# A change to a kernel

A Trainium2 kernel in raw Bass. Each change is traced through the code before it is run; then its result is given, and at the end why.

## The inputs

From the reference program:

~~~python
D_MODEL = 1024
BATCH = 1
SEQ = 256
DEPTH = 2
CHUNK = 64
Q_BLOCK = 128
EPS = 1e-6
N_A_LAYERS = DEPTH // 2
N_B_LAYERS = DEPTH - N_A_LAYERS
A_HEADS = 6
A_HEAD_DIM = 128
A_WIDTH = A_HEADS * A_HEAD_DIM
CONV_K = 4
B_HEADS = 6
QK_NOPE = 128
QK_ROPE = 64
V_HEAD = 128
Q_LORA = 256
KV_LORA = 256
B_WIDTH = B_HEADS * V_HEAD
ROPE_THETA = 10000.0
N_MEM = 256
MEM_HEADS = 4
MEM_HEAD_DIM = 64
MEM_WIDTH = MEM_HEADS * MEM_HEAD_DIM
D_FF = 2816
MIX_WIDTH = A_WIDTH + MEM_WIDTH
A_IN = 4 * A_WIDTH + 2 * A_HEADS + MEM_WIDTH
B_IN = Q_LORA + MEM_WIDTH
DEPTH_2 = 1
SSM_EXPAND = 2
SSM_D_INNER = SSM_EXPAND * D_MODEL
SSM_HEAD_DIM = 64
SSM_HEADS = SSM_D_INNER // SSM_HEAD_DIM
SSM_GROUPS = 8
SSM_HEADS_PER_GROUP = SSM_HEADS // SSM_GROUPS
SSM_STATE = 128
SSM_CONV = 4
SSM_CHUNK = 128
SSM_CONV_DIM = SSM_D_INNER + 2 * SSM_GROUPS * SSM_STATE
ATT_HEADS = 8
ATT_HEAD_DIM = 128
ATT_WIDTH = ATT_HEADS * ATT_HEAD_DIM
MOBA_BLOCK = 256
MOBA_TOPK = 3
N_BRANCHES = 2
LN_EPS = 1e-5
def setup_inputs(seed=0):
    out = dict(first_inputs(seed))
    for name, value in second_inputs(seed + 1).items():
        if name != "x":
            out[name + "_2"] = value
    for name, value in third_inputs(seed + 2).items():
        if name != "x":
            out[name + "_3"] = value
    return out
def setup_inputs(seed=0):
    import zlib
    import numpy as np
    out = dict(_drawn_inputs(seed))
    spreads = {}
    factors = {'mem_norm': 7.171,
     'b_q_norm': 6.995,
     'kv_in_norm': 4.39,
     'kv_lat_norm': 4.418,
     'ffn_norm_3': 6.903,
     'mix_norm_3': 22.776,
     'b_scale_3': 3.243}
    for name, (base, spread) in spreads.items():
        noise = np.random.default_rng([zlib.crc32(name.encode()), seed]).standard_normal(out[name].shape)
        drawn = base * np.exp(spread * noise) if base else spread * noise
        out[name] = __import__('jax').numpy.asarray(drawn.astype(out[name].dtype))
    for name, factor in factors.items():
        out[name] = (out[name] * factor).astype(out[name].dtype)
    return out
~~~

## The kernel

This version passes the check below. Parts that the changes do not touch are left out, as marked.

~~~python
from contextlib import ExitStack, contextmanager
import numpy as np
import concourse.bass as bass
from concourse import mybir
F32 = mybir.dt.float32
F32R = mybir.dt.float32r
I32 = mybir.dt.int32
ALU = mybir.AluOpType
ACT = mybir.ActivationFunctionType
AX_X = mybir.AxisListType.X
P = 128
D = 1024
# ... lines 13 to 24 left out
NH = 6
DK = 128
MEM = 256
MH, MD = 4, 64
ROPE = 64
LAT = 256
GRP = 8
HPG = 4
SH = GRP * HPG
# ... lines 34 to 40 left out
for _name, _cols in (("ident", P), ("ones", P), ("epsilon", 2), ("tri64", P), ("same64", P), ("upper64", P), ("tri128", P),
# ... lines 42 to 46 left out
def shape_constants():
# ... lines 48 to 53 left out
    put("ident", j == i)
# ... lines 55 to 79 left out
    def up(self, by=1):
        self.sent += by
        return self.sem, by
class Core:
    def __init__(self, nc, ctx, A):
        self.nc, self.ctx, self.A = nc, ctx, A
# ... lines 86 to 95 left out
        self.acc = ctx.enter_context(nc.psum_tensor("acc", [P, 4, 512], F32))
# ... lines 97 to 100 left out
        self.params = self.sb("params", [P, 4 * P])
        self.head_rows = self.sb("ssm_rows", [P, 3, SH])
        self.landed = [self.lasting(f"weights_landed_{s}") for s in range(SLOTS)]
        self.rounded = ctx.enter_context(nc.semaphore("weights_rounded"))
        self.split = ctx.enter_context(nc.semaphore("weights_split"))
# ... lines 106 to 109 left out
        self.turned, self.fed_hi, self.fed = (self.lasting("input_" + s) for s in ("turned", "rounded", "split"))
# ... lines 111 to 126 left out
    def c(self, name):
        a, b = CONSTS[name]
        return self.const[:, a:b]
    def count_of(self, name):
        if name not in self.semaphores:
            self.semaphores[name] = Count(self.ctx.enter_context(self.nc.semaphore(name)))
        return self.semaphores[name]
# ... lines 134 to 152 left out
    def rows(self, w, r0, kc):
# ... lines 154 to 159 left out
        _, kc, cols, _ = self.items[n]
        return self.raw[:, n % SLOTS, 0:kc * cols]
    def item(self, n):
        _, kc, cols, _ = self.items[n]
        return [w[:, n % SLOTS, 0:kc * cols].rearrange("p (k n) -> p k n", k=kc) for w in (self.wh, self.wl)]
    def load_weights(self, sp, upto=None):
        while self.issued < min(len(self.items), self.taken + SLOTS if upto is None else upto):
# ... lines 167 to 171 left out
            for cols, src in parts:
                sp.dma_start(self.raw_item(n).rearrange("p (k n) -> p k n", k=kc)[:, :, cols], src).then_inc(*landed.up(16))
# ... lines 174 to 211 left out
    def project(self, pe, n, out, pair, before=None):
# ... lines 213 to 323 left out
class Feed:
    def __init__(self, K, src, order, gain=None, norm=False, row=False):
        self.K, self.src, self.order, self.gain, self.norm, self.row = K, src, order, gain, norm, row
        self.turns_left = 4
    def begin(self, ready, late=False):
        K = self.K
        self.late = late
        self.ready = ready
        self.n, K.feeds = K.feeds, K.feeds + 1
# ... lines 333 to 339 left out
    def turn(self, pe, i):
        K = self.K
# ... lines 342 to 345 left out
        for c in range(4):
            at = half * 512 + c * P
            last = K.nc.tensor.transpose(self.bank(i)[:, c * P:(c + 1) * P], self.src[:, t, at:at + P], K.c("ident"))
        last.then_inc(*K.turned.up())
        self.turns_left -= 1
    def round_quarter(self, act, i):
        K, nc = self.K, self.K.nc
        t, half = self.order[i]
        act.wait_ge(*K.turned(4 * self.n + i + 1))
# ... lines 355 to 365 left out
        K, nc = self.K, self.K.nc
# ... lines 367 to 379 left out
    def square_rows(self, act):
        K, nc = self.K, self.K.nc
        if self.norm:
            for t in range(NT):
# ... lines 384 to 386 left out
                nc.scalar.activation(junk, self.src[:, t, :], ACT.Square, accum_out=K.root[:, t:t + 1])\
# ... lines 388 to 391 left out
    def invert_root(self, dve):
        K, nc = self.K, self.K.nc
# ... lines 394 to 398 left out
        if self.row:
            nc.vector.tensor_tensor(K.diag[:, :, :], K.c("ident").unsqueeze(1).to_broadcast([P, NT, P]),
# ... lines 401 to 407 left out
        K = self.K
# ... lines 409 to 412 left out
        K = self.K
# ... lines 414 to 430 left out
    def scalar_part(self, act):
        pass
    def vector_part(self, dve):
        pass
class FeedTail:
    early = True
    def __init__(self, K, feed):
        self.K, self.feed, self.order = K, feed, feed.order
    def begin(self):
        K = self.K
# ... lines 441 to 443 left out
    def reserve(self, e):
        pass
    def sync_part(self, sp):
        pass
    def scalar_part(self, act):
        K, feed = self.K, self.feed
# ... lines 450 to 457 left out
        K, feed = self.K, self.feed
# ... lines 459 to 469 left out
class NormTail:
    early = False
    order = BY_TOKENS
    def __init__(self, K, feed, gain, bias=None, first_tokens=False):
        self.K, self.feed, self.rows = K, feed, [v for v in (gain, bias) if v is not None]
# ... lines 475 to 478 left out
        K = self.K
# ... lines 480 to 484 left out
    def sync_part(self, sp):
        K = self.K
# ... lines 487 to 489 left out
        for i, row in enumerate(self.rows):
# ... lines 491 to 493 left out
        K, nc, feed = self.K, self.K.nc, self.feed
# ... lines 495 to 506 left out
    def vector_part(self, dve, last_item, alpha, scale_of):
        K, nc, feed = self.K, self.K.nc, self.feed
# ... lines 509 to 513 left out
        def norm(t):
# ... lines 515 to 523 left out
            if t == 0:
                dve.wait_ge(*K.rows_loaded(self.loaded_at + 16 * len(self.rows)))
# ... lines 526 to 558 left out
class Input:
    def __init__(self, K, src, chunks=DC, pair=None):
        self.K, self.src, self.chunks = K, src, chunks
        self.hi, self.lo = pair or (K.hi, K.lo)
        self.before = 0
        self.rounded, self.split = K.count_of("source_rounded"), K.count_of("source_split")
    def round_chunk(self, act, c):
        if c == 0:
            self.before = self.rounded.sent
        self.K.nc.scalar.activation(self.hi[:, c % DC, :], self.src[:, c, :], ACT.Copy).then_inc(*self.rounded.up())
    def split_chunk(self, dve, c):
        dve.wait_ge(*self.rounded(self.before + c + 1))
        self.K.nc.vector.tensor_tensor(self.lo[:, c % DC, :], self.src[:, c, :], self.hi[:, c % DC, :].bitcast(F32),
# ... lines 572 to 574 left out
            self.round_chunk(act, c)
    def vector_part(self, dve):
        for c in range(min(self.chunks, DC)):
            self.split_chunk(dve, c)
    def before_chunk(self, pe, k):
        pe.wait_ge(*self.split(k + 1))
    def sum_row(self, pe):
        pass
    def copy_row(self, act):
        pass
    def await_row(self, dve):
        pass
def plan_ffn(K, gate, up, g0, u0, down, gain, between=None):
    for s in range(NF):
        for k0 in (0, 4):
            K.halves(gate, up, g0 + s * FSTEP, u0 + s * FSTEP, k0, gain)
        if between:
            between(s)
        if s:
            K.rows(down, (s - 1) * FSTEP, 2)
    K.rows(down, (NF - 1) * FSTEP, 2)
def plan_rows(K, w):
    for r in range(0, w.shape[0], 2 * P):
        K.rows(w, r, 2)
def plan_columns(K, w, c0, n, gain=None):
    for c in range(c0, c0 + n, FSTEP):
        K.columns(w, c, min(FSTEP, c0 + n - c), w.shape[0] // P, gain)
# ... lines 602 to 615 stand in the diff
        groups.append((names, v.rearrange("n (c p) -> (n c) p", p=P)))
    K.g, pieces, at = {}, [], 0
    for names, v in groups:
        n = v.shape[0]
        for i, name in enumerate(names):
            K.g[name] = K.params[:, at + i * n // len(names):at + (i + 1) * n // len(names)]
        done = 0
        while done < n:
            k = min(n - done, P - (at + done) % P)
            pieces.append(((at + done) // P, (at + done) % P, k, v[done:done + k, :]))
# ... lines 626 to 637 stand in the diff
            for t in range(NT):
                sp.dma_start(K.x[:, t, :], A["x"][0, t * P:(t + 1) * P, :]).then_inc(*x_loaded[t].up(16))
            K.load_weights(sp)
            sp.dma_start(K.const[:, split_at:], A["consts"][:, split_at:]).then_inc(*K.constants_loaded.up(16))
            for i, row in enumerate((A["a_log_2"], A["dt_bias_2"], A["d_skip_2"])):
                sp.dma_start(K.head_rows[:, i, :], row.rearrange("(a h) -> a h", a=1).to_broadcast([P, SH]))\
                    .then_inc(*K.constants_loaded.up(16))
# ... lines 645 to 652 stand in the diff
            K.round_weights(act, 2)
            feed.square_rows(act)
            K.round_weights(act, LEAD)
# ... lines 656 to 673 stand in the diff
            K.split_weights(dve, LEAD)
def rms_norm(K, src, dst, gain, chunks=DC, squares=None):
    nc = K.nc
    squared, summed, rooted, inverse, normed = (K.count_of("norm_" + s) for s in
                                                ("squared", "summed", "rooted", "inverse", "normed"))
    sq = K.h if squares is None else squares
    with ExitStack() as e, K.stage() as (block, _):
        wide_root = e.enter_context(K.fresh("wide_root", [P, 2, T], F32))
        @block.sync
        def _(sp):
            K.load_weights(sp)
        @block.scalar
        def _(act):
            for c in range(0, chunks, 2):
                nc.scalar.activation(sq[:, c:c + 2, :], src[:, c:c + 2, :], ACT.Square).then_inc(*squared.up())
            act.wait_ge(*summed(1))
            nc.scalar.activation(wide_root[:, 0, :], K.acc[:, 0, 0:T], ACT.Sqrt, bias=K.c("epsilon")[:, 0:1],
                                 scale=1.0 / (chunks * P)).then_inc(*rooted.up())
        @block.tensor
        def _(pe):
            for c in range(chunks):
                pe.wait_ge(*squared(c // 2 + 1))
                last = nc.tensor.matmul(K.acc[:, 0, 0:T], K.c("ones"), sq[:, c, :], start=(c == 0), stop=(c == chunks - 1))
            last.then_inc(*summed.up())
        @block.vector
        def _(dve):
            dve.wait_ge(*rooted(1))
            nc.vector.reciprocal(wide_root[:, 1, :], wide_root[:, 0, :]).then_inc(*inverse.up())
            dve.wait_ge(*inverse(1))
            for c in range(chunks):
                nc.vector.scalar_tensor_tensor(out=dst[:, c, :], in0=src[:, c, :], scalar=gain[:, c:c + 1],
                                               in1=wide_root[:, 1, :], op0=ALU.mult, op1=ALU.mult).then_inc(*normed.up())
def ffn(K, feed, tail, alpha=1.0, join=True, keys=None):
# ... lines 707 to 853 left out
def project_out(K, src, chunks, tail, alpha=1.0, inp=None):
    nc, passed = K.nc, inp
    inp = inp or Input(K, src, chunks=chunks)
    items = chunks // 2
    with ExitStack() as e, K.stage(items, join=passed is not None) as (block, n0):
# ... lines 859 to 902 left out
def project_features(K, src, chunks, dst, pair=None):
    nc = K.nc
    added = K.count_of("output_added")
    inp = Input(K, src, chunks=chunks, pair=pair)
# ... lines 907 to 942 left out
    with K.stage(join=True) as (block, _):
# ... lines 944 to 949 left out
def attend(K, heads, terms, v_of, out_of, scale, mask=None, width=P):
    nc = K.nc
    scored, scaled, maxed, negated, exped, inverse, normed, turned, turned_copied, mixed, copied = (
        K.count_of("attention_" + s) for s in ("scored", "scaled", "maxed", "negated", "exped", "inverse",
                                             "normed", "turned", "turned_copied", "mixed", "copied"))
    with ExitStack() as e:
# ... lines 956 to 959 left out
        rows = lambda h: slice(64 * (h % 2), 64 * (h % 2) + 64) if width == 64 else slice(0, P)
        with K.stage() as (block, _):
# ... lines 962 to 965 left out
            def _(pe):
# ... lines 967 to 977 left out
                for h in range(heads + 1):
                    if h + 2 < heads:
                        scores(h + 2)
                    if h < heads:
# ... lines 982 to 984 left out
                        for t in range(NT):
                            for kt in range(NT):
                                last = nc.tensor.transpose(K.work[:, 2 + h % 2, kt * T + t * P:kt * T + (t + 1) * P],
                                                           p_[:, h % 2, t, kt * P:(kt + 1) * P], K.c("ident"))
                        last.then_inc(*turned.up())
                    if h >= 1:
                        g = h - 1
                        pe.wait_ge(*turned_copied(g + 1))
                        if g >= 2:
                            pe.wait_ge(*copied(g - 1))
                        for kt in range(NT):
                            last = nc.tensor.matmul(K.acc[rows(g), g % 2, 0:T], v_of(g, kt), pT[:, g % 2, kt, :],
# ... lines 997 to 999 left out
            def _(dve):
                for h in range(heads + 3):
# ... lines 1002 to 1026 left out
                    if h >= 3:
                        g = h - 3
                        dve.wait_ge(*mixed(g + 1))
                        nc.vector.tensor_copy(out_of(g), K.acc[rows(g), g % 2, 0:T]).then_inc(*copied.up())
            @block.scalar
            def _(act):
                for h in range(heads + 1):
                    if h < heads:
                        act.wait_ge(*negated(h + 1))
                        if h >= 2:
                            act.wait_ge(*turned(h - 1))
# ... lines 1038 to 1041 left out
                    if h >= 1:
                        g = h - 1
                        act.wait_ge(*turned(g + 1))
# ... lines 1045 to 1048 left out
def group_norm(K, src, groups, per, scale_width, floor, combine, scratch, squares):
# ... lines 1050 to 1052 left out
    pairs, columns = groups // 2, groups * NT
    with ExitStack() as e:
        sq, diag = squares, scratch
        col = e.enter_context(K.fresh("norm_columns", [P, 2, columns], F32))
        bank = lambda g: K.work[:, g % 4, :].rearrange("p (a t) -> p a t", a=2)
        steps = len(combine(0, bank(0)))
        with K.stage() as (block, _):
# ... lines 1060 to 1063 left out
            def _(act):
                for g in range(pairs):
                    if g >= 2:
                        act.wait_ge(*summed(g - 1))
                    nc.scalar.activation(sq[:, g % 2, :, :], src[:, 2 * g * per:2 * (g + 1) * per, :], ACT.Square)\
                        .then_inc(*squared.up())
                act.wait_ge(*averaged(1))
                nc.scalar.activation(col[:, 0, :], col[:, 0, :], ACT.Sqrt).then_inc(*rooted.up())
# ... lines 1072 to 1089 left out
            def _(dve):
                def make_diagonals(g):
                    if g >= 2:
                        dve.wait_ge(*rowed(g - 1))
                    nc.vector.tensor_tensor(
                        diag[:, g % 2, :, :], K.c("ident").unsqueeze(1).to_broadcast([P, 2 * NT, P]),
                        col[:, 1, 2 * NT * g:2 * NT * (g + 1)].unsqueeze(2).to_broadcast([P, 2 * NT, P]), ALU.mult)\
                        .then_inc(*spread.up())
                dve.wait_ge(*summed(pairs))
                nc.vector.scalar_tensor_tensor(out=col[:, 0, :], in0=K.acc[:, 0, 0:columns], scalar=1.0 / scale_width, in1=floor,
                                               op0=ALU.mult, op1=ALU.add).then_inc(*averaged.up())
                dve.wait_ge(*rooted(1))
                nc.vector.reciprocal(col[:, 1, :], col[:, 0, :]).then_inc(*inverse.up())
# ... lines 1103 to 1111 left out
def delta_mixer(K, feed):
    nc, A = K.nc, K.A
    N = NH * NT
    with ExitStack() as e:
# ... lines 1116 to 1140 left out
        def row(col):
            return col.unsqueeze(2).to_broadcast([P, N, P])
# ... lines 1143 to 1147 left out
        loaded, emptied = K.count_of("inputs_loaded"), K.count_of("projection_scaled")
# ... lines 1149 to 1154 left out
        turned, copied = K.count_of("transposed"), K.count_of("copied")
        prod = products
        with K.stage(11, join=True) as (block, n0):
            bank = lambda i: K.work[:, i % 3, :]
            two = lambda b: b.rearrange("p (m t) -> p m t", m=2)
            rstd = lambda rows, m: K.rstd[0:rows, 0:T].unsqueeze(1).to_broadcast([rows, m, T])
# ... lines 1161 to 1165 left out
            def _(pe):
# ... lines 1167 to 1178 left out
                def turn(j):
                    if j:
                        pe.wait_ge(*copied(j))
                    src = qkv[:, NH:2 * NH, :] if j < 3 else qkv[:, 2 * NH:3 * NH, :]
                    for i in range(4):
                        hh, t = 2 * (j % 3) + i // 2, i % 2
                        last = nc.tensor.transpose(K.acc[:, 3, i * P:(i + 1) * P], src[:, hh, t * P:(t + 1) * P], K.c("ident"))
                    last.then_inc(*turned.up())
# ... lines 1187 to 1201 left out
                for t in range(NT):
                    last = nc.tensor.transpose(K.work[:, 3, 2 * NH * t:2 * NH * (t + 1)], baT[:, 0, t * P:(t + 1) * P],
                                               K.c("ident")[0:2 * NH, 0:2 * NH])
# ... lines 1205 to 1237 left out
                spread_rows(K.c("ident"))
# ... lines 1239 to 1245 left out
            def _(act):
# ... lines 1247 to 1262 left out
                def take(j):
                    act.wait_ge(*turned(j + 1))
                    if j < 3:
                        nc.scalar.activation(ktok[:, 4 * j:4 * j + 4, :].rearrange("p n d -> p (n d)"), K.acc[:, 3, :], ACT.Copy)\
                            .then_inc(*copied.up())
                    else:
# ... lines 1269 to 1271 left out
                        last.then_inc(*copied.up())
# ... lines 1273 to 1424 left out
        with K.stage() as (block, _):
# ... lines 1426 to 1429 left out
            def _(pe):
                def multiply_first(q):
# ... lines 1432 to 1438 left out
                    for j in range(4):
                        n = 4 * (q % G) + j
                        last = nc.tensor.matmul(first_bank(q)[:, j * P:(j + 1) * P], CT[:, n, :],
                                                K.c("ident") if q < G else X[:, n, :], start=True, stop=True)
# ... lines 1443 to 1458 left out
            def _(dve):
# ... lines 1460 to 1462 left out
                ident = K.c("ident").unsqueeze(1).to_broadcast([P, 4, P])
# ... lines 1464 to 1466 left out
                for q in range(STEPS):
                    r = parts(q)
                    if q < G:
                        dve.wait_ge(*first(q + 1))
                        nc.vector.tensor_tensor(X[:, r, :], ident, four(first_bank(q)), ALU.subtract).then_inc(*updated.up())
                        nc.vector.tensor_tensor(XT[:, r, :], ident, CT[:, r, :], ALU.subtract).then_inc(*updated.up())
# ... lines 1473 to 1523 left out
        with K.stage(3) as (block, n0):
# ... lines 1525 to 1539 left out
            def six(bank0, hh, rows=slice(0, P)):
                return K.work[rows, bank0 + hh // 4, (hh % 4) * P:(hh % 4 + 1) * P]
            def flat(bank0, rows=slice(0, P)):
                return K.work[rows, bank0:bank0 + 2, :].rearrange("p b i -> p (b i)")[:, 0:NH * P]\
# ... lines 1544 to 1602 left out
                        K.split_weights(dve, n0 + c + 1 + LEAD)
                dve.wait_ge(*outs(C))
                nc.vector.tensor_copy(o.rearrange("p h t -> p (h t)"), K.acc[:, 0:3, :].rearrange("p b i -> p (b i)"))\
                    .then_inc(*vec.up())
        def out_norm(g_, r):
            return [lambda: nc.vector.scalar_tensor_tensor(out=o[:, g_:g_ + 2, :], in0=o[:, g_:g_ + 2, :], scalar=K.g["aout"][:, 0:1],
                                                           in1=r, op0=ALU.mult, op1=ALU.mult),
                    lambda: nc.vector.tensor_tensor(K.h[:, g_:g_ + 2, :], o[:, g_:g_ + 2, :], gate[:, g_:g_ + 2, :], ALU.mult)]
        group_norm(K, o, NH, 1, float(DK), floor, out_norm, WT[:, 0:4 * NT, :].rearrange("p (b n) i -> p b n i", b=2),
                   E[:, 0:8, :].rearrange("p (b a t) i -> p b a (t i)", b=2, a=2))
        inner.close()
        attend_memory(K, 0, qm)
def attend_memory(K, layer, qm):
    r = lambda h: slice(64 * (h % 2), 64 * (h % 2) + 64)
    attend(K, MH,
           lambda h, t: [(qm[r(h), h // 2, t * P:(t + 1) * P], K.mem_k[r(h), layer, h // 2, :])],
           lambda h, kt: K.mem_v[:, layer, kt, h * MD:(h + 1) * MD],
           lambda h: K.h[r(h), NH + h // 2, :], MD ** -0.5, width=64)
class MemoryKeys:
    early, late = 0, 4
    def __init__(self, K, e):
        self.K = K
        sb = lambda name, shape, dt=F32: e.enter_context(K.fresh(name, shape, dt))
        self.mem, self.col = sb("mem_tokens", [P, NT, D]), sb("mem_columns", [P, 3, NT])
        self.hi, self.lo = sb("mem_hi", [P, DC, T], F32R), sb("mem_lo", [P, DC, T], F32R)
        self.loaded, self.passed, self.turned = (K.count_of(s) for s in ("inputs_loaded", "projection_passed_on", "transposed"))
# ... lines 1629 to 1640 stand in the diff
            for c in range(4):
                at = half * 512 + c * P
                last = K.nc.tensor.transpose(K.acc[:, j, c * P:(c + 1) * P], self.mem[:, t, at:at + P], K.c("ident"))
            last.then_inc(*self.turned.up())
    def expand(self, pe, n):
        K, nc = self.K, self.K.nc
        pe.wait_ge(*self.split(4))
        for layer in range(2):
            K.project(pe, n + layer, K.acc[:, layer, :], (self.hi, self.lo))
        for layer in range(2):
            wh, wl = K.item(n + 2 + layer)
            K.arrived(pe, n + 2 + layer)
            for t in range(NT):
                o, ts = K.acc[:, 2 + layer, t * T:(t + 1) * T], slice(t * P, (t + 1) * P)
                for c in range(DC):
                    nc.tensor.matmul(o, self.hi[:, c, ts], wh[:, c], start=(c == 0), stop=False)
                    nc.tensor.matmul(o, self.hi[:, c, ts], wl[:, c], start=False, stop=False)
                    last = nc.tensor.matmul(o, self.lo[:, c, ts], wh[:, c], start=False, stop=(c == DC - 1))
            last.then_inc(K.used, 1)
        pe.wait_ge(*self.passed(4))
    def prepare(self, act):
        K, nc, col = self.K, self.K.nc, self.col
        act.wait_ge(*self.loaded(16))
        for t in range(NT):
            nc.scalar.activation(self.lo[:, 4 * t:4 * t + 4, :].rearrange("p c i -> p (c i)"), self.mem[:, t, :], ACT.Square,
                                 accum_out=col[:, 0, t:t + 1]).then_inc(*self.squared.up())
        act.wait_ge(*self.squared(NT))
# ... lines 1668 to 1674 stand in the diff
        for t in range(NT):
            nc.vector.tensor_scalar(self.mem[:, t, :], self.mem[:, t, :], col[:, 2, t:t + 1], None, ALU.mult)\
                .then_inc(*self.normed.up())
    def square(self, act):
# ... lines 1679 to 1687 stand in the diff
                                              scale=K.g["mem_norm"][:, at:at + 1])
# ... lines 1689 to 1694 stand in the diff
            for c in range(4):
                at = 4 * half + c
                last = K.nc.vector.scalar_tensor_tensor(
                    out=self.lo[:, at, t * P:(t + 1) * P], in0=K.acc[:, j, c * P:(c + 1) * P],
                    scalar=K.g["mem_norm"][:, at:at + 1], in1=self.hi[:, at, t * P:(t + 1) * P].bitcast(F32),
                    op0=ALU.mult, op1=ALU.subtract)
            last.then_inc(*self.split.up())
    def take(self, act, n):
        K, nc = self.K, self.K.nc
        for i in range(4):
            K.round_weights(act, n + i + 1 + LEAD)
            act.wait_ge(K.used, n + i + 1)
            nc.scalar.activation((K.mem_k if i < 2 else K.mem_v)[:, i % 2, :, :], K.acc[:, i, :].rearrange("p (m t) -> p m t", m=2),
                                 ACT.Copy).then_inc(*self.passed.up())
    def sines(self, act):
        pass
    def angles(self, dve):
        pass
    def tables(self, dve):
        pass
class LatentKeys:
    ROUND = 1.5 * 2.0 ** 23
    REST = 2 * np.pi - 6.28125
    TURN = (6.28125, round(REST * 2 ** 23) / 2 ** 23, REST - round(REST * 2 ** 23) / 2 ** 23)
    early, late = 2, NH // 2
    def __init__(self, K, e):
        self.K = K
        sb = lambda name, shape, dt=F32: e.enter_context(K.fresh(name, shape, dt))
        K.k_nope, K.k_rope = sb("k_nope", [P, NH, T]), sb("k_rope", [ROPE, 1, T])
        K.v_mla = sb("v_mla", [P, NT, NH * P])
        K.cos, K.sin = sb("cos", [ROPE, T]), sb("sin", [ROPE, T])
# ... lines 1726 to 1728 left out
        self.loaded, self.scaled, self.passed = (K.count_of(s) for s in (
            "inputs_loaded", "projection_scaled", "projection_passed_on"))
# ... lines 1731 to 1737 left out
        K = self.K
# ... lines 1739 to 1741 left out
        K = self.K
# ... lines 1743 to 1747 left out
        K, nc = self.K, self.K.nc
# ... lines 1749 to 1771 left out
    def prepare(self, act):
        pass
# ... lines 1774 to 1777 left out
        K, nc = self.K, self.K.nc
# ... lines 1779 to 1785 left out
        K, nc = self.K, self.K.nc
# ... lines 1787 to 1800 left out
        K, nc = self.K, self.K.nc
# ... lines 1802 to 1807 left out
        K, nc = self.K, self.K.nc
# ... lines 1809 to 1819 left out
        K, nc, ang, k = self.K, self.K.nc, self.ang, self.turns
# ... lines 1821 to 1838 left out
        K, nc = self.K, self.K.nc
# ... lines 1840 to 1844 left out
def latent_mixer(K, feed, tail):
    nc = K.nc
    HEADS, W = MH + NH, P + ROPE
    with ExitStack() as e:
# ... lines 1849 to 1854 left out
        scored, scaled, maxed, negated, exped, inverse, normed, turned, taken, mixed, rounded, split = (
            K.count_of("attention_" + s) for s in (
                "scored", "scaled", "maxed", "negated", "exped", "inverse", "normed", "turned", "turned_copied", "mixed",
# ... lines 1858 to 1865 left out
        rows = lambda h: slice(64 * (h % 2), 64 * (h % 2) + 64) if h < MH else slice(0, P)
        chunk = lambda h: h // 2 if h < MH else h - MH + 2
        scale = lambda h: MD ** -0.5 if h < MH else W ** -0.5
        with K.stage(8, join=True) as (block, n0):
# ... lines 1870 to 1878 left out
            def _(pe):
                def scores(h):
                    if h >= 2:
                        pe.wait_ge(*scaled(h - 1))
                    for t in range(NT):
                        if h < MH:
                            ts = tokens[t][0]
                            last = nc.tensor.matmul(K.work[:, h % 2, t * T:(t + 1) * T], qm[rows(h), h // 2, ts],
                                                    K.mem_k[rows(h), 1, h // 2, :], start=True, stop=True)
# ... lines 1888 to 1894 left out
                def turn(h):
# ... lines 1896 to 1898 left out
                    if h < MH:
                        for t in range(NT):
                            for kt in range(NT):
                                last = nc.tensor.transpose(K.work[:, 2, kt * T + t * P:kt * T + (t + 1) * P],
                                                           p_[:, h % 2, t, kt * P:(kt + 1) * P], K.c("ident"))
                    else:
                        for at in range(3):
                            last = nc.tensor.transpose(K.work[:, 2, at * P:(at + 1) * P], flat(p_, h)[:, at * P:(at + 1) * P],
                                                       K.c("ident"))
                    last.then_inc(*turned.up())
                def mix(h):
# ... lines 1910 to 1912 left out
                    for kt in range(NT):
                        if h < MH:
                            last = nc.tensor.matmul(K.work[rows(h), 3, 0:T], K.mem_v[:, 1, kt, h * MD:(h + 1) * MD], pT[:, h % 2, kt, :],
# ... lines 1916 to 2003 left out
            def _(act):
                def exps(h):
                    act.wait_ge(*negated(h + 1))
                    if h >= 2:
                        act.wait_ge(*turned(h - 1))
# ... lines 2009 to 2012 left out
                def take(h):
                    act.wait_ge(*turned(h + 1))
# ... lines 2015 to 2018 left out
                def attended(h):
                    act.wait_ge(*mixed(h + 1))
                    nc.scalar.activation(K.hi[rows(h), chunk(h), :], K.work[rows(h), 3, 0:T], ACT.Copy).then_inc(*rounded.up())
# ... lines 2022 to 2067 left out
            def _(dve):
# ... lines 2069 to 2095 left out
                def attended(h):
                    dve.wait_ge(*rounded(h + 1))
                    nc.vector.tensor_tensor(K.lo[rows(h), chunk(h), :], K.work[rows(h), 3, 0:T],
                                            K.hi[rows(h), chunk(h), :].bitcast(F32), ALU.subtract).then_inc(*split.up())
# ... lines 2100 to 2159 left out
def hybrid_attention(K, feed, dtT):
    nc, bg = K.nc, K.g["b_gate"]
    with ExitStack() as e:
# ... lines 2163 to 2168 left out
        valued, passed, scored, scaled, maxed, negated, exped, inverse, normed, turned, taken, mixed, rounded, split, opened, gated = (
            K.count_of("attention_" + s) for s in (
                "values", "projected", "scored", "scaled", "maxed", "negated", "exped", "inverse", "normed", "turned",
                "turned_copied", "mixed", "attended_rounded", "attended_split", "gate_opened", "gated"))
        with K.stage(21, join=True) as (block, n0):
# ... lines 2174 to 2181 left out
            def _(pe):
# ... lines 2183 to 2198 left out
                def turn(h):
# ... lines 2200 to 2202 left out
                    for at in range(3):
                        last = nc.tensor.transpose(K.acc[:, 2 + h % 2, at * P:(at + 1) * P], flat(p_, h)[:, at * P:(at + 1) * P],
                                                   K.c("ident"))
                    last.then_inc(*turned.up())
# ... lines 2207 to 2252 left out
            def _(act):
# ... lines 2254 to 2256 left out
                def copy_turned(h):
                    act.wait_ge(*turned(h + 1))
# ... lines 2259 to 2277 left out
                for hs in range(8):
# ... lines 2279 to 2282 left out
                    if hs >= 2:
                        act.wait_ge(*turned(hs - 1))
# ... lines 2285 to 2352 left out
def hybrid_conv(K, xbc, xdt, btok, zt, dtT, dt, dt2, dskip, before):
# ... lines 2354 to 2357 left out
    opened, zeroed, raw, tap, silued, vec, exps, small, summed, turned, copied = (K.count_of("conv_" + s) for s in (
# ... lines 2359 to 2361 left out
    with ExitStack() as e:
        pad = e.enter_context(K.fresh("conv_pad", [P, 2, 2, 3 + T], F32))
        summed_taps = e.enter_context(K.fresh("conv_sum", [P, 2, 2, T], F32))
        with K.stage(ITEMS + 2, join=True) as (block, n0):
# ... lines 2366 to 2369 left out
            def _(pe):
                def turn(i):
                    pe.wait_ge(*silued(i + 1))
                    if i >= 3:
                        pe.wait_ge(*copied(i - 2))
                    for t in range(1 if i < 4 else NT):
                        for m in range(2):
                            last = nc.tensor.transpose(K.acc[:, 1 + i % 3, t * T + m * P:t * T + (m + 1) * P],
                                                       xbc[:, 2 * pair_of(i) + m, t * P:(t + 1) * P], K.c("ident"))
                    last.then_inc(*turned.up())
                for i in range(ITEMS + 2):
# ... lines 2381 to 2383 left out
                    if i == 0:
                        pe.wait_ge(*before)
                        for t in range(NT):
                            last = nc.tensor.transpose(K.acc[:, 0, SH * t:SH * (t + 1)], dtT[:, 0, t * P:(t + 1) * P],
                                                       K.c("ident")[0:SH, 0:SH])
# ... lines 2389 to 2435 left out
            def _(dve):
                def take(i):
                    dve.wait_ge(*turned(i + 1))
# ... lines 2439 to 2447 left out
                    last.then_inc(*copied.up())
# ... lines 2449 to 2507 left out
        return copied(0), opened(0)
class Passed:
# ... lines 2510 to 2513 left out
    def scalar_part(self, act):
        pass
    def vector_part(self, dve):
        pass
def hybrid_gates(K, xbc, xlo, zt, before, tail):
# ... lines 2519 to 2523 left out
    with ExitStack() as e:
# ... lines 2525 to 2527 left out
        diag, col = sb("y_diagonals", [P, 2, 2 * NT, P]), sb("y_columns", [P, 2, GRP * NT])
        tmp = zt[:, :, :, :].rearrange("p b m t -> p b (m t)")
        with K.stage(18, join=True) as (block, n0):
# ... lines 2531 to 2539 left out
            def _(pe):
# ... lines 2541 to 2549 left out
                def rows(r):
# ... lines 2551 to 2556 left out
                for i in range(2, 12):
# ... lines 2558 to 2564 left out
                    if i == 5:
                        rows(0)
                        rows(1)
                    if i in (9, 10):
                        rows(i - 7)
# ... lines 2570 to 2585 left out
            def _(act):
# ... lines 2587 to 2589 left out
                def root(half):
                    act.wait_ge(*summed(4 * half + 4))
                    cols = slice(4 * NT * half, 4 * NT * (half + 1))
                    nc.scalar.activation(col[:, 0, cols], K.acc[:, 0, cols], ACT.Sqrt, bias=K.c("epsilon")[:, 1:2],
# ... lines 2594 to 2628 left out
            def _(dve):
                def diagonals(r):
                    if r >= 2:
                        dve.wait_ge(*rowed(r - 1))
                    nc.vector.tensor_tensor(
                        diag[:, r % 2, :, :], K.c("ident").unsqueeze(1).to_broadcast([P, 2 * NT, P]),
                        col[:, 1, 2 * NT * r:2 * NT * (r + 1)].unsqueeze(2).to_broadcast([P, 2 * NT, P]), ALU.mult)\
                        .then_inc(*spread.up())
                def inverted(half):
                    dve.wait_ge(*rooted(half + 1))
                    cols = slice(4 * NT * half, 4 * NT * (half + 1))
                    nc.vector.reciprocal(col[:, 1, cols], col[:, 0, cols]).then_inc(*inverse.up())
# ... lines 2641 to 2691 left out
def state_space(K, xbc, xdt, btok, dt2, dskip, before):
    nc = K.nc
    da, acum, edec = dt2[:, 0, :], dt2[:, 1, :], dt2[:, 3, :]
    with ExitStack() as e:
# ... lines 2696 to 2707 left out
        with K.stage(join=True) as (block, _):
# ... lines 2709 to 2806 left out
            def _(act):
                def spread(q):
# ... lines 2809 to 2811 left out
                    col = da[:, t * SH + HPG * g:t * SH + HPG * (g + 1)]
                    nc.scalar.activation(dab[:, q % 2, :, :], col.unsqueeze(2).to_broadcast([P, HPG, P]), ACT.Copy)\
# ... lines 2814 to 2834 left out
        before = hybrid_attention(K, x_in, dtT)
# ... lines 2836 to 2843 left out
        before = hybrid_conv(K, xbc, xdt, btok, zt, dtT, dt, dt2, dskip, before)
        before = state_space(K, xbc, xdt, btok, dt2, dskip, before)
# ... lines 2846 to 2848 left out
        project_out(K, None, DC, tail, alpha=ALPHA, inp=passed)
def gating_mixer(K, feed, tail):
    nc, A = K.nc, K.A
    with ExitStack() as e:
# ... lines 2853 to 2858 left out
        loaded, turned, masked, step, rooted, spread, mixed, gated, multiplied, activated = (K.count_of(s) for s in (
            "inputs_loaded", "transposed", "sgu_masked", "sgu_step", "sgu_rooted", "sgu_scaled", "sgu_mixed", "sgu_gated",
# ... lines 2861 to 2863 left out
        with K.stage(24, join=True) as (block, n0):
# ... lines 2865 to 2878 left out
            def _(pe):
# ... lines 2880 to 2915 left out
                for i in range(8):
# ... lines 2917 to 2919 left out
                    if i == 4:
                        pe.wait_ge(*loaded(32))
                        for b in range(2):
                            for j in range(4):
                                last = nc.tensor.transpose(K.acc[:, 2 + b, j * P:(j + 1) * P], ws[:, 4 * b + j, :], K.c("ident"))
                            last.then_inc(*turned.up())
# ... lines 2926 to 2969 left out
            def _(dve):
                def mask_weights():
                    for b in range(2):
                        dve.wait_ge(*turned(b + 1))
# ... lines 2974 to 3036 left out
def pool_mixer(K, feed, tail):
    nc = K.nc
    PAD, scale = 16, K.g["pool_scale"]
    with ExitStack() as e:
# ... lines 3041 to 3044 left out
        cleared, step, ready = (K.count_of(s) for s in ("copied", "pool_step", "pool_ready"))
        scaled, rounded, split = (K.count_of(s) for s in ("projection_scaled", "source_rounded", "source_split"))
        y_rounded, y_split = K.count_of("attention_attended_rounded"), K.count_of("attention_attended_split")
        with K.stage(12, join=True) as (block, n0):
# ... lines 3049 to 3103 left out
            def _(dve):
                K.split_weights(dve, n0 + LEAD)
                for m in (a, b, c):
                    nc.vector.memset(m[:, :, 0:PAD], 0.0).then_inc(*cleared.up())
                feed.await_row(dve)
                dve.wait_ge(*cleared(3))
                for j in range(4):
# ... lines 3111 to 3117 left out
                    src = a
                    for n in range(g + 1):
                        dst = (b, c)[n % 2]
                        nc.vector.tensor_tensor(dst[:, :, PAD:], src[:, :, PAD:], src[:, :, PAD - 2 ** n:PAD + T - 2 ** n], ALU.add)\
                            .then_inc(*step.up())
                        dve.wait_ge(*step(step.sent))
                        src = dst
                    nc.vector.tensor_tensor(src[:, :, PAD:PAD + 16], src[:, :, PAD:PAD + 16],
# ... lines 3126 to 3130 left out
                    nc.vector.scalar_tensor_tensor(out=pooled[:, j % 2, :, :], in0=src[:, :, PAD:], scalar=1.0 / WINDOWS[g],
# ... lines 3132 to 3146 left out
def build(nc, A, out):
    with ExitStack() as ctx:
        K = Core(nc, ctx, A)
        memory = ctx.enter_context(ExitStack())
        K.mem_k = memory.enter_context(K.fresh("mem_keys", [P, 2, 2, MEM], F32))
        K.mem_v = memory.enter_context(K.fresh("mem_values", [P, 2, NT, MH * MD], F32))
# ... lines 3153 to 3159 left out
        plan_ffn(K, gu[0], gu[0], 0, FF, dn[0], "ffn1_0", memory_items)
# ... lines 3161 to 3171 left out
        plan_ffn(K, gu[1], gu[1], 0, FF, dn[1], "ffn1_1", latent_items)
        plan_columns(K, A["b_w_in"][0], 0, LAT + MH * MD, "mix_1")
        for i in range(2):
            K.columns(A["b_w_uq"][0], 3 * (P + ROPE) * i, 3 * (P + ROPE), 2)
        for r in (NH * P, 0, 2 * P, 4 * P):
            K.rows(A["w_out"][1], r, 2)
# ... lines 3178 to 3198 left out
        for h in range(2, GH):
            plan_columns(K, A["a_w_in_3"][0], 2 * P * h, 2 * P)
            K.rows(A["a_w_out_3"][0], 2 * P * (h - 2), 2)
        for h in range(GH - 2, GH):
            K.rows(A["a_w_out_3"][0], 2 * P * h, 2)
# ... lines 3204 to 3209 left out
        for g in (2, 1, 0):
            grouped(g)
            K.rows(A["b_w_out_3"][0], 2 * P * (g + 1), 2)
        K.rows(A["b_w_out_3"][0], 0, 2)
# ... lines 3214 to 3219 left out
        with ExitStack() as K.ctx2:
            start(K, first)
            mix, second = mixer(K.g["mix_0"]), next_ffn()
# ... lines 3223 to 3236 left out
        ffn(K, plain[0], tails[0], alpha=ALPHA)
# ... lines 3238 to 3251 left out
_INS = ("x mem positions ffn1_norm ffn1_w_gu ffn1_w_down mix_norm ffn2_norm ffn2_w_gu ffn2_w_down w_out mem_norm "
# ... lines 3253 to 3261 left out
    arrays, A = {}, {}
# ... lines 3263 to 3265 left out
        A[name] = nc.dram_tensor(f"in_{name}", a.shape, mybir.dt.from_np(a.dtype), kind="ExternalInput").ap()
# ... lines 3267 to 3270 left out
~~~

## The check

Each version is built for the chip and then run in the instruction-level simulator with its race detector on. The run must end, and the outputs must be finite and agree with the reference within bounds. A version can fail by a data race, a semaphore race, a deadlock, NaN or inf, wrong values, a read of memory that it has not written, or a refusal by the build. The simulator fills memory that was never written with NaN and refuses most reads of bytes that still belong to an earlier tile.

## Change 1, to the kernel above

~~~diff
--- before.py
+++ after.py
@@ -602,14 +602,17 @@
 def start(K, feed):
     nc, A = K.nc, K.A
     rows = K.ctx2.enter_context(K.fresh("vector_rows", [P, 4, P], F32))
+    K.vector_rows = rows
     cleared, turned, copied = (K.count_of(s) for s in ("rows_cleared", "transposed", "copied"))
     first_constants, vectors_loaded = K.count_of("identity_loaded"), K.count_of("vectors_loaded")
+    first_vectors = K.count_of("inputs_loaded")
     x_loaded = [K.count_of(f"x_tile_{t}_loaded") for t in range(NT)]
     vectors = [("mem_norm", A["mem_norm"]), ("kv_in", A["kv_in_norm"]), ("kvlat", A["kv_lat_norm"]), ("bq", A["b_q_norm"][0]),
                ("aout", A["a_out_norm"][0]), ("conv_b", A["conv_b_2"]), ("ssm_norm", A["ssm_norm_w_2"]),
                ("b_gate", A["b_gate_2"]), ("v_gain", A["a_v_norm_3"][0]), ("pool_scale", A["b_scale_3"][0])]
-    groups = [([name], v.rearrange("(c p) -> c p", p=P)) for name, v in vectors]
-    for names, v in ((["ffn1_0", "ffn1_1"], A["ffn1_norm"]), (["mix_0", "mix_1"], A["mix_norm"]),
+    groups = [(["ffn1_0", "ffn1_1"], A["ffn1_norm"].rearrange("n (c p) -> (n c) p", p=P))]
+    groups += [([name], v.rearrange("(c p) -> c p", p=P)) for name, v in vectors]
+    for names, v in ((["mix_0", "mix_1"], A["mix_norm"]),
                      (["ffn2_0", "ffn2_1"], A["ffn2_norm"]), (["mix3_0", "mix3_1"], A["mix_norm_3"]),
                      (["ffn3_00", "ffn3_01", "ffn3_10", "ffn3_11"], A["ffn_norm_3"].rearrange("a b d -> (a b) d")),
                      ([f"conv_a{k}" for k in range(4)], A["a_conv"][0]), ([f"conv_s{k}" for k in range(4)], A["conv_w_2"])):
@@ -626,12 +629,17 @@
             done += k
         at += n
     assert at <= 4 * P
+    _, _, urgent, urgent_src = pieces.pop(0)
+    K.first_params = urgent
     split_at = CONSTS["tri64"][0]
     with K.stage(join=True) as (block, _):
         feed.begin(lambda i: x_loaded[feed.order[i][0]](16))
         @block.gpsimd
         def _(pool):
             nc.gpsimd.memset(rows[:, :, :], 0.0).then_inc(*cleared.up())
+            pool.wait_ge(*cleared(1))
+            for tile, p, k, src in pieces:
+                nc.gpsimd.dma_start(rows[p:p + k, tile, :], src).then_inc(*vectors_loaded.up(16))
         @block.sync
         def _(sp):
             sp.dma_start(K.const[:, 0:split_at], A["consts"][:, 0:split_at]).then_inc(*first_constants.up(16))
@@ -645,8 +653,7 @@
         @block.scalar
         def _(act):
             act.wait_ge(*cleared(1))
-            for tile, p, k, src in pieces:
-                act.dma_start(rows[p:p + k, tile, :], src).then_inc(*vectors_loaded.up(16))
+            act.dma_start(rows[0:urgent, 0, :], urgent_src).then_inc(*first_vectors.up(16))
             for i in range(4):
                 feed.round_quarter(act, i)
             act.wait_ge(*copied(1))
@@ -656,18 +663,16 @@
         @block.tensor
         def _(pe):
             pe.wait_ge(*first_constants(16))
+            pe.wait_ge(*first_vectors(16))
+            nc.tensor.transpose(K.acc[:, 0, 0:urgent], rows[0:urgent, 0, :], K.c("ident")[0:urgent, 0:urgent]).then_inc(*turned.up())
             for i in range(4):
                 feed.turn(pe, i)
-            pe.wait_ge(*vectors_loaded(16 * len(pieces)))
-            for tile in range(4):
-                last = nc.tensor.transpose(K.acc[:, 0, tile * P:(tile + 1) * P], rows[:, tile, :], K.c("ident"))
-            last.then_inc(*turned.up())
         @block.vector
         def _(dve):
+            dve.wait_ge(*turned(1))
+            nc.vector.tensor_copy(K.params[:, 0:urgent], K.acc[:, 0, 0:urgent]).then_inc(*copied.up())
             for i in range(4):
                 feed.split_quarter(dve, i)
-            dve.wait_ge(*turned(1))
-            nc.vector.tensor_copy(K.params[:, :], K.acc[:, 0, :]).then_inc(*copied.up())
             dve.wait_ge(*copied(1))
             K.split_weights(dve, 2)
             feed.invert_root(dve)
@@ -1629,12 +1634,18 @@
         self.squared, self.rooted, self.inverse, self.normed = (
             K.count_of("norm_" + s) for s in ("squared", "rooted", "inverse", "normed"))
         self.rounded, self.split = K.count_of("source_rounded"), K.count_of("source_split")
+        self.vectors_loaded, self.vectors_copied = K.count_of("vectors_loaded"), K.count_of("copied")
     def sync_part(self, sp):
         sp.dma_start(self.mem[:, :, :], self.K.A["mem"][0].rearrange("(t p) d -> p t d", p=P)).then_inc(*self.loaded.up(16))
     def project(self, pe, n):
-        pass
+        K = self.K
+        pe.wait_ge(*self.vectors_loaded(0))
+        for tile in range(4):
+            last = K.nc.tensor.transpose(K.acc[:, 1, tile * P:(tile + 1) * P], K.vector_rows[:, tile, :], K.c("ident"))
+        last.then_inc(*self.turned.up())
     def sum_squares(self, pe):
         K = self.K
+        pe.wait_ge(*self.vectors_copied(1))
         for j in range(4):
             t, half = j // 2, j % 2
             pe.wait_ge(*self.normed(t + 1))
@@ -1668,7 +1679,9 @@
         nc.scalar.activation(col[:, 1, :], col[:, 0, :], ACT.Sqrt, bias=K.c("epsilon")[:, 0:1], scale=1.0 / D)\
             .then_inc(*self.rooted.up())
     def scale(self, dve):
-        nc, col = self.K.nc, self.col
+        K, nc, col = self.K, self.K.nc, self.col
+        dve.wait_ge(*self.turned(1))
+        nc.vector.tensor_copy(K.params[:, K.first_params:], K.acc[:, 1, K.first_params:]).then_inc(*self.vectors_copied.up())
         dve.wait_ge(*self.rooted(1))
         nc.vector.reciprocal(col[:, 2, :], col[:, 1, :]).then_inc(*self.inverse.up())
         dve.wait_ge(*self.inverse(1))
@@ -1679,9 +1692,10 @@
         pass
     def root_and_round(self, act):
         K = self.K
+        act.wait_ge(*self.vectors_copied(1))
         for j in range(4):
             t, half = j // 2, j % 2
-            act.wait_ge(*self.turned(j + 1))
+            act.wait_ge(*self.turned(j + 2))
             for c in range(4):
                 at = 4 * half + c
                 last = K.nc.scalar.activation(self.hi[:, at, t * P:(t + 1) * P], K.acc[:, j, c * P:(c + 1) * P], ACT.Copy,
@@ -1689,6 +1703,7 @@
             last.then_inc(*self.rounded.up())
     def normalise(self, dve):
         K = self.K
+        dve.wait_ge(*self.vectors_copied(1))
         for j in range(4):
             t, half = j // 2, j % 2
             dve.wait_ge(*self.rounded(j + 1))
~~~

### Trace

1. Hunks in order.
   - `start`, setup: publishes `K.vector_rows`, adds `first_vectors = K.count_of("inputs_loaded")`, and moves the `ffn1_norm` group to the front.
   - `start`, pieces: the first piece is popped as urgent. The remaining DMAs move from the scalar queue to gpsimd.
   - `start`, scalar: issues one DMA into `rows[0:urgent, 0, :]`, incrementing `first_vectors`.
   - `start`, tensor and vector: a small transpose into `K.acc[:, 0, 0:urgent]` and its copy to `K.params` now come first. The four full transposes are removed.
   - `MemoryKeys.__init__` and `project`: the four full transposes go to `K.acc` bank 1.
   - `sum_squares`, `scale`, `root_and_round`, `normalise`: waits on `vectors_copied`, a copy of the remaining columns, and `turned(j + 1)` becomes `turned(j + 2)`.

2. Piece arithmetic. `ffn1_norm` has 2 layers of 1024, so the rearranged view has 16 rows of 128. At `at = 0`, `k = min(16, 128) = 16`, giving piece (0, 0, 16, src). `pieces.pop(0)` yields `urgent = 16`. `K.g["ffn1_0"]` is columns 0 to 7 and `ffn1_1` is 8 to 15. `mem_norm` starts at column 16. A later group crossing a tile boundary is split by `P - (at + done) % P`, and the total is unchanged, so `assert at <= 4 * P` still holds. Rows and columns agree.

3. Operand legality. The transpose takes `rows[0:16, 0, :]` (16 partitions, 128 columns) with `K.c("ident")[0:16, 0:16]` and writes [128, 16] fp32 in bank 0. The kernel forms the same kind of operand with `K.c("ident")[0:SH, 0:SH]`. VectorE reads PSUM and writes SBUF. The gpsimd DMAs touch DRAM and SBUF only, with no cast visible. These operands are legal.

4. Are the bytes of `rows` written before each read? The gpsimd memset increments `cleared`, gpsimd waits `cleared(1)` before its DMAs, and scalar waits it before the urgent DMA. The late pieces touch partitions 16 and up of tile 0, plus the other tiles, so they do not overlap rows 0 to 15. The first transpose waits `first_vectors(16)`. `project` waits `vectors_loaded(0)`. The `Count` call body is left out; `return copied(0), opened(0)`, handed to a later stage, shows a zero argument used for everything sent before that point. On that reading all late pieces are covered.

5. Do the `turned` and `copied` counts agree? In `start`, PE raises `turned` once and DVE raises `copied` once. In the memory stage, `project` makes `turned` 1 and `sum_squares` makes it 2, 3, 4, 5. `root_and_round` waits `turned(j + 2)`: 2 for j=0, 3 for j=1, 5 for j=3. `scale` waits `turned(1)` and raises `vectors_copied` to 1. In these two stages only PE raises the first and only DVE the second, so the counts match.

6. PSUM. `sum_squares` overwrites bank 1 at j=1, but first does `pe.wait_ge(*self.vectors_copied(1))`, after DVE's read. Bank 0 in `start` is read by DVE before `scale` in DVE order, and the same wait covers it. The old code wrote bank 0 straight after the four `feed.turn` calls with no printed wait on their readers, which suggests `feed.bank` lies elsewhere; its line is left out. Whether the ffn uses bank 1 around `project` is also left out.

7. Can `K.params` be read early? Weight rounding in `start` needs `ffn1_0`, columns 0 to 7. Scalar waits `copied(1)` before `K.round_weights(act, 2)`, and DVE waits it before `K.split_weights(dve, 2)`. `mem_norm` is read in `root_and_round` and `normalise`, both after `vectors_copied(1)`. The late copy writes columns 16 and up, disjoint from gains being read. Covered where printed.

8. Is there a cycle in `start`? DVE waits for PE's small transpose, PE waits for the urgent DMA, scalar issues that DMA after the gpsimd memset, and gpsimd waits only on itself. In the memory stage `scale` waits `project`, and `sum_squares` waits `scale`, which it already did through `normed`. No printed cycle.

9. The name `inputs_loaded`. `first_vectors` is `K.count_of("inputs_loaded")`, and `MemoryKeys.loaded` is the same `Count`, since `count_of` caches by name. Increments: scalar's urgent DMA, +16 in `start`; the sync queue's memory-token DMA, `.then_inc(*self.loaded.up(16))`, +16 in the ffn. Waits: PE at 16, then scalar at base 16 plus 16, which is 32. The wait at 32 needs both. The wait at 16 can be met by either DMA, unless the sync engine is held until PE has passed or the urgent DMA has landed.

10. What holds the sync engine? Its printed lines in `start` load constants, x tiles, weights and head rows. None waits on `first_vectors`, `copied` or `turned`. A stage barrier could hold it. `project_out` uses `join=passed is not None`, so a join goes with a handed-over input. `rms_norm` uses plain `K.stage()` and reads its source with no wait. So a join appears to mean no barrier, and `ffn` defaults to `join=True`. The first `ffn` call and its sync body are left out. If `sync_part` runs ahead of a blocking weight load, nothing orders the memory DMA after the PE wait.

11. Consequence. The Trainium skill's DMA page warns that when two DMAs in flight share one semaphore, a threshold may pass before the earlier has landed, because the later one's engine completions fill the count. PE could then pass at 16 and transpose rows whose urgent DMA has not landed. A blocking load of a reused weight slot ahead of `sync_part` would close this, because rounding waits `copied(1)`; that order is not printed.

12. Weighing. Piece order, counts, PSUM reuse and parameter reads close on printed lines or strong hints. The one open fault is the wait `first_vectors(16)`, which a second DMA on another queue can satisfy. The forecast is a semaphore race on `inputs_loaded`, with substantial doubt because the sync body of the ffn is unseen.

Verdict before the run: it fails with a semaphore race (chance of passing: 42 in 100).

### Result

The version failed with a semaphore race.

~~~text
SemaphoreRace: SP (I-190) increments semaphore 131:inputs_loaded from 16 to 32 and is not ordered after PE (I-132)'s wait for it >= 16, which can be met by Activation (I-95) (incremented it to 16) and also by this update: on hardware the wait may pass after either.
~~~

## Trying a fix

Steps 9 to 11 found this fault: PE (I-132) waits for `inputs_loaded` to reach 16, Activation (I-95) supplies that in `start`, and SP (I-190), likely the memory-token DMA, raises it from 16 to 32 without being ordered after that wait.

~~~diff
--- before.py
+++ after.py
@@ -606,5 +606,4 @@
     cleared, turned, copied = (K.count_of(s) for s in ("rows_cleared", "transposed", "copied"))
     first_constants, vectors_loaded = K.count_of("identity_loaded"), K.count_of("vectors_loaded")
-    first_vectors = K.count_of("inputs_loaded")
     x_loaded = [K.count_of(f"x_tile_{t}_loaded") for t in range(NT)]
     vectors = [("mem_norm", A["mem_norm"]), ("kv_in", A["kv_in_norm"]), ("kvlat", A["kv_lat_norm"]), ("bq", A["b_q_norm"][0]),
@@ -654,5 +653,5 @@
         def _(act):
             act.wait_ge(*cleared(1))
-            act.dma_start(rows[0:urgent, 0, :], urgent_src).then_inc(*first_vectors.up(16))
+            act.dma_start(rows[0:urgent, 0, :], urgent_src).then_inc(*first_constants.up(16))
             for i in range(4):
                 feed.round_quarter(act, i)
@@ -663,6 +662,5 @@
         @block.tensor
         def _(pe):
-            pe.wait_ge(*first_constants(16))
-            pe.wait_ge(*first_vectors(16))
+            pe.wait_ge(*first_constants(32))
             nc.tensor.transpose(K.acc[:, 0, 0:urgent], rows[0:urgent, 0, :], K.c("ident")[0:urgent, 0:urgent]).then_inc(*turned.up())
             for i in range(4):
~~~

The urgent DMA now shares `identity_loaded` with the identity DMA, and PE waits for 32, the sum of both, so neither order of landing can release it early. The memory-token DMA has `inputs_loaded` to itself again at that point, and no semaphore is added. Left-out users of `identity_loaded` are unlikely. The larger risk is a fault the race hid: use of bank 1 around `project` in the ffn, or the lifetime of `rows`. Chance of passing: 77 in 100.

The patched version passed the check.

The run confirms that the check accepts the wait `first_constants(32)`; the patched version was not run on a chip. The patch cures the fault. It gives up no overlap, since PE already waited for both DMAs before its first transpose. That `identity_loaded` has no left-out users was a guess in the forecast, and the run raised nothing against it.

## Why change 1 failed

The rule comes from the message and from how a wait for at least a count works. An increment that such a wait did not count is safe when it is ordered after the wait, or after the increments that the wait counted. Otherwise an increment of the same size, as here, can stand in for one of them.

Before the change, PE waited for `vectors_loaded(16 * len(pieces))`, the full total of the vector DMAs on a semaphore of their own. `start` did not touch `inputs_loaded`.

The Trainium skill's DMA page says that completions of two DMAs sharing a semaphore can fill a count before the earlier one has landed. If that happened, PE would transpose rows that the urgent DMA had not filled, giving wrong gains for the first rounding. Such harm on a chip is possible but was not run; whether an unprinted line delays the SP load in practice is not shown.

The trace in hindsight. The decisive steps were 9, which found the two thresholds on one cached name, and 10, which found no printed line holding SP back. Both hold. Step 9 named only the increments in `start` and `MemoryKeys`; `delta_mixer`, `LatentKeys` and `gating_mixer` fetch `inputs_loaded` too, with their increments left out, and the message names none of them. Step 10 rested on the unprinted sync body of `ffn`; the message settles that SP's increment is not ordered after PE's wait, so the blocking slot load that step 11 allowed for does not supply that order. Step 4 read `vectors_loaded(0)` as everything sent so far, and step 6 left `feed.bank` and the use of bank 1 around `project` open. The patched version keeps those lines and passed. No second fault showed.

To carry over. When a change gives a new DMA a semaphore fetched by a shared name, list every other increment under that name. Check that each is needed to reach the new wait's threshold, or is ordered after that wait or after the increments that it counts.
